# A change to a kernel

A Trainium2 kernel in raw Bass. Each change is traced through the code before it is run; then its result is given, and at the end why.

## The inputs

From the reference program:

~~~python
D_MODEL = 2048
BATCH = 1
SEQ = 512
DEPTH = 1
HEAD_DIM = 64
N_Q_HEADS = 16
N_KV_HEADS = 2
GROUP = N_Q_HEADS // N_KV_HEADS
WINDOW = 128
BLOCK = 128
ROT_DIM = HEAD_DIM // 4
ROPE_THETA = 500000.0
Q_W = N_Q_HEADS * HEAD_DIM
KV_W = N_KV_HEADS * HEAD_DIM
SSM_W = D_MODEL // 2
SSM_GC = 16
SSM_G = SSM_W // SSM_GC
SSM_P = 64
D_FF = 4 * D_MODEL
MIX_W = Q_W + SSM_W
IN_W = Q_W + 2 * KV_W + SSM_W + 2 * D_MODEL
EPS = 1e-6
kernel_name = "hybrid_swa_sink_s5_gated_block"
_drawn_inputs = setup_inputs
def setup_inputs(seed: int = 0) -> dict:
    key = jax.random.key(seed)
    ks = jax.random.split(key, 24)
    f32 = jnp.float32
    nrm = lambda k, shp, s: jax.random.normal(k, shp, f32) * s
    x = jax.random.normal(ks[0], (BATCH, SEQ, D_MODEL), f32)
    gain = lambda k: 1.0 + nrm(k, (DEPTH, D_MODEL), 0.02)
    n_idx = jnp.arange(SSM_P, dtype=f32)
    lam_re = -0.5 + nrm(ks[9], (DEPTH, SSM_G, SSM_P), 0.01)
    lam_im = jnp.pi * n_idx[None, None, :] + nrm(ks[10], (DEPTH, SSM_G, SSM_P), 0.01)
    log_dt = jax.random.uniform(ks[11], (DEPTH, SSM_G), f32, math.log(1e-3), math.log(1e-1))
    return {
        "x": x,
        "norm_mix_pre": gain(ks[1]),
        "norm_mix_post": gain(ks[2]),
        "norm_mlp_pre": gain(ks[3]),
        "norm_mlp_post": gain(ks[4]),
        "w_in": nrm(ks[5], (DEPTH, D_MODEL, IN_W), D_MODEL ** -0.5),
        "sinks": nrm(ks[6], (DEPTH, N_Q_HEADS), 0.5),
        "lam_re": lam_re,
        "lam_im": lam_im,
        "log_dt": log_dt,
        "b_re": nrm(ks[12], (DEPTH, SSM_G, SSM_P, SSM_GC), (2 * SSM_GC) ** -0.5),
        "b_im": nrm(ks[13], (DEPTH, SSM_G, SSM_P, SSM_GC), (2 * SSM_GC) ** -0.5),
        "c_re": nrm(ks[14], (DEPTH, SSM_G, SSM_GC, SSM_P), (2 * SSM_P) ** -0.5),
        "c_im": nrm(ks[15], (DEPTH, SSM_G, SSM_GC, SSM_P), (2 * SSM_P) ** -0.5),
        "d_skip": nrm(ks[16], (DEPTH, SSM_G, SSM_GC), 1.0),
        "w_glu": nrm(ks[17], (DEPTH, SSM_W, 2 * SSM_W), SSM_W ** -0.5),
        "w_branch": nrm(ks[18], (DEPTH, MIX_W, D_MODEL), (MIX_W // 2) ** -0.5),
        "w_out": nrm(ks[19], (DEPTH, D_MODEL, D_MODEL), D_MODEL ** -0.5),
        "w_up": nrm(ks[20], (DEPTH, D_MODEL, D_FF), D_MODEL ** -0.5),
        "w_down": nrm(ks[21], (DEPTH, D_FF, D_MODEL), D_FF ** -0.5),
    }
def setup_inputs(seed=0):
    import zlib
    import numpy as np
    out = dict(_drawn_inputs(seed))
    spreads = {}
    factors = {'norm_mix_pre': 2.876,
     'norm_mix_post': 3.72,
     'norm_mlp_pre': 14.307,
     'norm_mlp_post': 52.522,
     'sinks': 6.081,
     'lam_re': 200.0,
     'lam_im': 38.0,
     'log_dt': 39.944,
     'b_re': 52.896,
     'b_im': 52.96,
     'c_re': 52.76,
     'c_im': 53.168}
    for name, (base, spread) in spreads.items():
        noise = np.random.default_rng([zlib.crc32(name.encode()), seed]).standard_normal(out[name].shape)
        drawn = base * np.exp(spread * noise) if base else spread * noise
        out[name] = __import__('jax').numpy.asarray(drawn.astype(out[name].dtype))
    for name, factor in factors.items():
        out[name] = (out[name] * factor).astype(out[name].dtype)
    return out
~~~

## The kernel

This version passes the check below. Parts that the changes do not touch are left out, as marked.

~~~python
from contextlib import ExitStack
import numpy as np
import concourse.bass as bass
from concourse import mybir
F32 = mybir.dt.float32
F32R = mybir.dt.float32r
I32 = mybir.dt.int32
ALU = mybir.AluOpType
ACT = mybir.ActivationFunctionType
AX = mybir.AxisListType.X
P = 128
T = 512
D = 2048
FF = 4 * D
HEAD = 64
N_Q, N_KV = 16, 2
SSM_W, SSM_G, SSM_C, SSM_S = 1024, 64, 16, 64
ROT, THETA = 16, 500000.0
EPS = 1e-6
KT = D // P
CT = SSM_W // P
ST = SSM_G * SSM_S // P
NW = SSM_S * CT
RING = 4
EJ = 8
QC = T // 2
LC = QC // 2
N_SSM0, SSM_PER = 37, 7
NPOW = 9
TT_N = T // P
U_Q, U_U, U_GATE = 0, 20, 36
U_GLU, U_BR, U_OUT, U_UP = 100, 116, 148, 180
N_GROUP = FF // 512
N_UNIT = U_UP + 8 * N_GROUP
# ... lines 35 to 40 stand in the diff
WIN = 192
LOG2E = 1.4426950408889634
LN2_HI, LN2_LO = 0.693359375, -2.12194440e-4
MAGIC = 12582912.0
EXP_COEF = [1 / 5040., 1 / 720., 1 / 120., 1 / 24., 1 / 6., 0.5, 1.0]
TWO_PI = (6.28125, 0.00193500518798828125, 3.0199159819e-7)
PI_SAFE = 3.1415925
class Count:
    def __init__(self, sem):
        self.sem, self.n, self.turn, self.per = sem, 0, None, 0
    def value(self):
        return self.n if self.turn is None else self.turn * self.per + self.n
    def enter(self, turn, first, per):
        self.turn, self.per, self.at = turn, per, self.n
        self.n -= first * per
    def leave(self, first, end):
        done = self.n + first * self.per - self.at
        assert done == self.per, f"{self.sem}: {done} a turn, {self.per} given"
        self.n = self.at + (end - first) * self.per
        self.turn, self.per = None, 0
# ... lines 61 to 66 stand in the diff
    base = (nc.sbuf_base + 31) // 32 * 32
    def at(name, shape, kib, dt=F32):
        return nc.alloc_sbuf_tensor_at(name, [P] + shape, dt, offset=base + int(kib * 1024))
    RAW = at("w_raw", [RING, 4, 256], 0)
    WH = at("w_hi", [RING, 4, 256], 16, F32R)
    WL = at("w_lo", [RING, 4, 256], 32, F32R)
    HH = at("h_hi", [KT, T], 48, F32R)
    HL = at("h_lo", [KT, T], 80, F32R)
    YH = at("y_hi", [CT, T], 144, F32R)
    YL = at("y_lo", [CT, T], 160, F32R)
    OSH = at("o_ssm_hi", [CT, T], 80, F32R)
    OSL = at("o_ssm_lo", [CT, T], 96, F32R)
    ML = at("m_lo", [KT, T], 144, F32R)
    XT = at("x", [KT, T], 112)
    U = at("u", [CT, T], 112)
    Q = at("q", [8, T], 128)
    MH = at("m_hi", [KT, T], 112, F32R)
    NPB = 12
    PB = at("probs", [NPB, 2, 256], 144)
    PTB = at("probs_t", [2, 2, 4, P], 168)
    ROPE = at("rope", [2, T], 168)
    KV = at("kv_raw", [2, T], 172)
# ... lines 89 to 107 left out
    CST = [at(f"c_stage{k}", [2, 4, 2, 32], kib) for k, kib in enumerate((188.75, 202.5))]
    E = [at(f"rotation{k}", [4, 2, LC], kib) for k, kib in enumerate((191, 170.125))]
    PT = [at("rotation_tmp0", [2 * T // 2], 202.5), at("rotation_tmp1", [T], 164.125)]
    UHL = at("u_hi_lo", [2, T], 174.125, F32R)
    V = at("states", [2, 4, 2, QC + 2], 144)
    M0 = at("prod_cos", [2, QC], 160.125)
    M1 = at("prod_sin", [2, QC], 162.125)
    GS = at("gate_stage", [2, T], 178.125)
    BW = [at(f"b_weights{k}", [2, 2, 2, P], kib) for k, kib in enumerate((195, 166.125))]
    OAH = at("o_attn_hi", [CT, T], 48, F32R)
    OAL = at("o_attn_lo", [CT, T], 64, F32R)
    SG = at("glu_gate", [T], 176)
    OT = at("glu_out", [T], 178)
    GA = at("gate_attn", [2, T], 180)
    GB = at("gate_ssm", [2, T], 184)
    TA = at("branch_attn", [2, T], 188)
    TB = at("branch_sum", [2, T], 192)
    Z = at("mixed", [TT_N, D], 80)
    HL2 = at("h2_lo", [2, KT, 2 * P], 80, F32R)
    HH2 = at("h2_hi", [2, KT, 2 * P], 48, F32R)
    HH2F = at("x1_squares_unused", [D], 152)
    JUNK = at("squares_unused", [TT_N, T], 72)
# ... lines 130 to 135 stand in the diff
    WHD = [at(f"wd_hi{k}", [4, T], kib, F32R) for k, kib in enumerate((16, 24, 64))]
    WLD = [at(f"wd_lo{k}", [4, T], kib, F32R) for k, kib in enumerate((32, 40, 191))]
    ACC = at("mlp_acc", [2, 7, 2, T], 48)
    AF = [at(f"a_first_group{k}", [4, 2, 256], kib) for k, kib in enumerate((112, 120, 128, 136, 168, 104))]
    AS = [at(f"a_second_group{k}", [3, 2, 256], kib) for k, kib in enumerate((144, 150, 156, 162, 176, 182))]
    PLAIN = [at(f"wd_plain{k}", [4, T], kib) for k, kib in enumerate((128, 136, 168, 104))]
    X1F = [at(f"x1_back{t}", [D], kib) for t, kib in enumerate((144, 152, 160, 176))]
    G3 = at("gain_row_last", [D], 0)
    JUNK2 = at("final_squares_unused", [2, T], 8)
    DG = at("rstd_diagonal", [TT_N, P], 192)
    RSTD = at("rstd", [T], 199)
    IDENT = at("ident", [P], 201)
    ONES = at("ones", [P], 202)
    RSTD2 = at("rstd_mlp", [T], 202.5)
    G1C = at("gain_row", [T], 204.5)
    SSQ = at("row_square_sums", [TT_N, 4], 206.5)
    ROW = at("row_scalars", [8, TT_N], 206.5625)
    PW = at("powers", [NPOW, 2, ST], 204.5)
    MAG = at("decay_squared", [ST], 206.75)
    GAIN = at("gain", [4, KT], 206.875)
    COLS = at("cols", [32], 207.125)
    CY = at("carry", [6, 4], 207.25)
# ... lines 158 to 164 left out
    with ExitStack() as ctx:
        main = ctx.enter_context(nc.psum_tensor("main", [P, 4, T], F32))
        side = ctx.enter_context(nc.psum_tensor("side", [P, 4, T], F32))
        def sem(name):
            return ctx.enter_context(nc.semaphore(name))
        raw_landed = [sem(f"raw_landed{s}") for s in range(RING)]
        hi_ready, lo_ready, unit_done = sem("hi_ready"), sem("lo_ready"), sem("unit_done")
# ... lines 172 to 193 left out
            sem("bu_done"), sem("bu_read"), sem("state_ready"),
            sem("c_done"), sem("y_read"), sem("y_ready"))
        c_landed, bs_landed, gate_ready, gate_stored = (
            [sem("c_landed0"), sem("c_landed1")], sem("bs_landed"), sem("gate_ready"), sem("gate_stored"))
        rot_ready, pool_step, start_ready = sem("rot_ready"), sem("pool_step"), sem("start_ready")
        coef_ready, coef_turned, rows_ready, coef_stored, coef_landed = (
            sem("coef_ready"), sem("coef_turned"), sem("rows_ready"), sem("coef_stored"), sem("coef_landed"))
        ca_ready, bst_ready, cb_done, cbt_ready = (
            sem("ca_ready"), sem("bst_ready"), sem("cb_done"), sem("cbt_ready"))
        yh_ready, yl_ready, oah_ready, oal_ready = (
            sem("yh_ready"), sem("yl_ready"), sem("oah_ready"), sem("oal_ready"))
        sig_ready, osh_ready, osl_ready = sem("sig_ready"), sem("osh_ready"), sem("osl_ready")
        ga_landed, gb_landed, br_ready, mh_ready, ml_ready = (
            sem("ga_landed"), sem("gb_landed"), sem("br_ready"), sem("mh_ready"), sem("ml_ready"))
        sq_ready, row_done, row_std, x1_ready, x1_stored = (
            sem("sq_ready"), sem("row_done"), sem("row_std"), sem("x1_ready"), [sem(f"x1_stored{t}") for t in range(TT_N)])
        xr_landed, g1_landed, g3_landed = (
            [sem(f"xr_landed{t}") for t in range(TT_N)], sem("g1_landed"), sem("g3_landed"))
        turned, h2h_ready, h2l_ready, row_mixed = (
            sem("turned"), sem("h2h_ready"), sem("h2l_ready"), sem("row_mixed"))
        x1sq_ready, diag_ready, spread_done, rstd2_ready = (
            sem("x1sq_ready"), sem("diag_ready"), sem("spread_done"), sem("rstd2_ready"))
# ... lines 216 to 224 stand in the diff
        x1_back, out_ready, out_stored = sem("x1_back"), sem("out_ready"), sem("out_stored")
        dve_step = sem("dve_step")
        def x1_count(t, k):
            whole = t + 1 if t % 2 == 0 else t + k // 4 + 1
            return whole + 3 * (t // 2)
        def out_banks(i):
            return main if i % 2 else side
        S11, S12, S21, S22, S4, S5, S7 = range(7)
        FIRST = ((0, 3, S21), (1, 2, S5), (2, 1, S22), (3, 0, S12))
        SECOND = ((0, 2, S4), (1, 1, S7), (2, 0, S11))
        def is_first(s):
            return PASSES[s // PER][2]
        def column_of(s):
            return PASSES[s // PER][1]
        def pair_of(s):
            return PASSES[s // PER][0] * PER + s % PER
        def products_of(s):
            return FIRST if is_first(s) else SECOND
        def opens(s):
            p = s // PER
            return p == 0 or PASSES[p - 1][1:] != PASSES[p][1:]
        def closes(s):
            p = s // PER
            return s % PER == PER - 1 and (p + 1 == len(PASSES) or PASSES[p + 1][1:] != PASSES[p][1:])
        first_at, n_done, n_closed = [], [], 0
        for s in range(N_SET):
            first_at.append(n_closed)
            n_done.append(2 * sum(not closes(x) for x in range(s)))
            n_closed += len(products_of(s)) if closes(s) else 0
        N_PROD, N_DONE = n_closed, 2 * sum(not closes(x) for x in range(N_SET))
        def first_product(s):
            return first_at[s]
        def is_fresh(s):
            return PASSES.index(next(p for p in PASSES if p[1:] == PASSES[s // PER][1:])) in (s // PER, s // PER - 1) and s < 5 * PER
# ... lines 259 to 265 stand in the diff
        raw_sets = [s for s in range(N_SET) if is_first(s) or not is_early(s)]
        def third_of(s):
            return seconds.index(s)
        def raw_of(s):
            return raw_sets.index(s)
        def used(s, half):
            if s >= N_SET:
                return wd_done, N_DONE + 2 * (s - N_SET) + half + 1
            if closes(s):
                return prod_done, first_product(s) + (2 if half == 0 else len(products_of(s)))
            return wd_done, n_done[s] + half + 1
        def weights_of(s):
            return slice(0, 3) if is_first(s) else slice(1, 4)
        def set_buffer(s):
            return (s % 2, s % 2, s % 2, s % 2, 2, 0)[max(0, s - N_SET + 2)] if s >= N_SET else s % 2
        def pair_sums(s):
            raw = RAWD[raw_of(s) % 3]
            return TS[s % 2], raw, raw[:, slice(1, 3) if is_first(s) else slice(0, 2)]
        def set_part(s, half):
            if s >= N_SET:
                return PLAIN[s - N_SET][:, 2 * half:2 * half + 2]
            if half == (1 if is_first(s) else 0):
                return TS[s % 2][:]
            return RAWD[raw_of(s) % 3][:, 1:3] if is_first(s) else T3[third_of(s) % 2][:].unsqueeze(1)
        def part_ops(s, half):
            return slice(2 * half, 2 * half + (1 if half and s < N_SET and not is_first(s) else 2))
# ... lines 292 to 316 left out
        def _(sp):
            for h, landed in enumerate((first_raw, raw_landed[0])):
                sp.dma_start(RAW[:, 0, 2 * h:2 * h + 2],
                             wstream[0].rearrange("p (k m) -> p k m", k=4)[:, 2 * h:2 * h + 2]).then_inc(landed, 16)
            for k in (2, 3):
                sp.dma_start(XT[:, k], xT[k]).then_inc(x_first[k], 16)
            for n in range(1, RING):
                if n >= 2:
                    sp.wait_ge(*x_pair(n))
                sp.dma_start(RAW[:, n], wstream[n].rearrange("p (k m) -> p k m", k=4)).then_inc(raw_landed[n], 16)
            with sp.Fori(1, N_UNIT // RING) as i:
                for s in range(RING):
                    sp.wait_ge(lo_ready, (i - 1) * RING + s + 1)
                    sp.dma_start(RAW[:, s], wstream[i * RING + s].rearrange("p (k m) -> p k m", k=4)
                                 ).then_inc(raw_landed[s], 16)
            for n, s in enumerate(raw_sets):
                if n == 0:
                    sp.wait_ge(lo_ready, N_UNIT - 4)
                elif n < 3:
                    sp.wait_ge(lo_ready, N_UNIT - 3 + n)
                else:
                    x = raw_sets[n - 3]
                    if not is_early(x):
                        sp.wait_ge(wd_sum, summed.index(x) + 1)
                    if is_first(x):
                        sp.wait_ge(wd_lo, 2 * x + 1)
                    else:
                        sp.wait_ge(wd_third, thirds.index(x) + 1)
                if n == PER:
                    sp.wait_ge(a_stored, 16 * N_PAIR)
                    sp.wait_ge(unit_done, N_UNIT)
                    for kk in (4, 5):
                        sp.dma_start(AF[kk][:], a_dram[kk][:, 0:4]).then_inc(ax_landed[kk], 16)
                if n == PER + 3:
                    for kk in (4, 5):
                        sp.dma_start(AS[kk][:], a_dram[kk][:, 4:7]).then_inc(ay_landed[kk], 16)
                r, w = slice(1 if is_early(s) else 0, 3), weights_of(s)
                sp.dma_start(RAWD[n % 3][:, r], wdown[column_of(s), pair_of(s)][:, w.start + r.start:w.stop]
# ... lines 355 to 361 stand in the diff
                sp.dma_start(X1F[t][:], x1_dram[t]).then_inc(x1_back, 16)
            n = 0
            for t, parts in enumerate((1, 1, 1, 2)):
                for cb in range(2):
                    x = (first_rows, scaled_rows)[cb](t)
                    for c in range(parts):
                        n += 1
                        sp.wait_ge(out_ready, n)
                        r = slice(c * (2 // parts), (c + 1) * (2 // parts))
                        sp.dma_start(out[t][:, cb * 1024 + r.start * T:cb * 1024 + r.stop * T].rearrange("p (n c) -> p n c", c=T),
                                     x[:, r]).then_inc(out_stored, 16)
            sp.wait_ge(out_stored, 16 * n)
        @block.gpsimd
        def _(pool):
            nc.gpsimd.memset(ONES[:], 1.0).then_inc(ones_set, 1)
            for k in range(3):
                pool.dma_start(tmp[k][:], params[k]).then_inc(par_landed, 16)
            for r in range(2, KT // 2):
                if r < 5:
                    pool.wait_ge(x_first[r - 1], 16)
                else:
                    pool.wait_ge(*x_pair(r - 3))
# ... lines 384 to 396 left out
            for q in range(4):
                for g in range(2):
                    r = 32 * q + 16 * g
                    pool.dma_start(CW[r:r + 16].rearrange("p k (c s) -> p k c s", c=CT),
                                   coef_dram[:, :, q, g].unsqueeze(0).to_broadcast([16, 4, CT, SSM_S])
# ... lines 402 to 407 left out
            ptt = nc.gpsimd.tensor_tensor
            def rotation(c):
# ... lines 410 to 414 left out
                while n < LC:
                    k = n.bit_length()
                    pr, pi = (PW[:, k, x, tiles].unsqueeze(2).unsqueeze(3).to_broadcast([P, 4, 2, n]) for x in range(2))
                    by_sin = PT[min(c, 1)][:, 0:8 * n].rearrange("p (q r j) -> p q r j", q=4, r=2)
                    ptt(rot[:, :, :, n:2 * n], rot[:, :, :, 0:n], pr, ALU.mult)
                    plink(ptt(by_sin, rot[:, :, :, 0:n], pi, ALU.mult))
                    ptt(rot[:, :, 0, n:2 * n], rot[:, :, 0, n:2 * n], by_sin[:, :, 1], ALU.subtract)
                    ins = ptt(rot[:, :, 1, n:2 * n], rot[:, :, 1, n:2 * n], by_sin[:, :, 0], ALU.add)
# ... lines 423 to 437 left out
            def coef(k, c, width):
                x = AST[:, k, 4 * c:4 * c + 4]
                if width == 1:
                    return x.unsqueeze(2).to_broadcast([P, 4, 32])
                return x.unsqueeze(2).unsqueeze(3).to_broadcast([P, 4, 2, 32])
            def c_by_a(c):
# ... lines 444 to 446 left out
                ptt(ca, raw, coef(2, c, 2), ALU.mult)
                plink(ptt(t, raw, coef(3, c, 2), ALU.mult))
                ptt(ca[:, :, 0], ca[:, :, 0], t[:, :, 1], ALU.subtract)
                ptt(ca[:, :, 1], ca[:, :, 1], t[:, :, 0], ALU.add).then_inc(ca_ready, 1)
                pool.wait_ge(ca_ready, c + 1)
            def b_by_state(c):
# ... lines 453 to 456 left out
                ptt(BS[:, :, 0], BSR[:, :, 0], coef(0, c, 1), ALU.mult)
                ptt(BS[:, :, 1], BSR[:, :, 1], coef(4, c, 1), ALU.mult)
                plink(ptt(t, BSR[:], coef(1, c, 2), ALU.mult))
                ptt(BS[:, :, 0], BS[:, :, 0], t[:, :, 1], ALU.subtract)
                ptt(BS[:, :, 1], BS[:, :, 1], t[:, :, 0], ALU.subtract).then_inc(bst_ready, 1)
# ... lines 462 to 487 left out
            def load_gain(b):
                pool.dma_start(G1C[:], gain_rows[0:1, b * T:b * T + T].to_broadcast([P, T])).then_inc(g1_landed, 16)
            def load_x(t):
                pool.dma_start(XR[t][:], x_rows[t]).then_inc(xr_landed[t], 16)
            load_gain(0)
            for t in range(3):
                load_x(t)
            for b in range(1, 4):
                pool.wait_ge(bank_read, B_OUT + b)
                load_gain(b)
            pool.wait_ge(unit_done, U_OUT + 28)
            load_x(3)
            def block_sums(k):
                pool.wait_ge(a_ready, k + 1)
                ptt(OPS[:, 4:6], OPS[:, 1:3], OPS[:, 0:1].to_broadcast([P, 2, 256]), ALU.subtract)
                ptt(OPS[:, 6], OPS[:, 1], OPS[:, 3], ALU.subtract)
                ptt(OPS[:, 7:9], OPS[:, 0:3:2], OPS[:, 3:4].to_broadcast([P, 2, 256]), ALU.subtract).then_inc(sums_ready, 1)
            def store_blocks(k, n):
                pool.wait_ge(ops_lo, k + 1)
                pool.dma_start(a_dram[k][:, 0:n], STG[:, 0:n].bitcast(F32)).then_inc(a_stored, 16)
            def third_sum(s):
                n = third_of(s)
                raw = RAWD[raw_of(s) % 3]
                pool.wait_ge(wd_landed[raw_of(s) % 3], 16 * (raw_of(s) // 3 + 1))
# ... lines 512 to 517 stand in the diff
                x = ACC[:, 0, i]
# ... lines 519 to 529 stand in the diff
        @block.scalar
        def _(act):
            def hi(n, s, turns):
                act.wait_ge(raw_landed[s], turns * 16 + 16)
                if not isinstance(n, int) or n >= RING:
                    act.wait_ge(unit_done, n - (RING - 1))
                nc.scalar.activation(WH[:, s], RAW[:, s], ACT.Copy).then_inc(hi_ready, 1)
            def unit(n0, j, i=0, per=0):
                hi(i * per + (n0 + j), (n0 + j) % RING, i * (per // RING) + (n0 + j) // RING)
            act.dma_start(GAIN[:], gains.rearrange("p (a k) -> p a k", a=4)).then_inc(small_landed, 16)
            for k in range(2):
                act.dma_start(XT[:, k], xT[k]).then_inc(x_first[k], 16)
            def h_hi(ks):
                for k in ks:
                    if k < 4:
                        act.wait_ge(x_first[k], 16)
                    elif k % 2 == 0:
                        act.wait_ge(*x_pair(k // 2))
                    nc.scalar.activation(HH[:, k], XT[:, k], ACT.Copy, scale=GAIN[:, 0, k:k + 1]).then_inc(xh_ready, 1)
            def x_square(n):
                if n >= 2:
                    act.wait_ge(xsum_step, 1)
                nc.scalar.activation(SQX[:, n % 2], XT[:, 4 * n:4 * n + 4], ACT.Square).then_inc(xsq_ready, 1)
# ... lines 553 to 556 left out
            act.wait_ge(raw_landed[0], 16)
# ... lines 558 to 809 left out
            def plain_hi(k):
                act.wait_ge(a_ready, k + 1)
                if k >= 1:
                    act.wait_ge(a_stored, 16 * k)
                if k < N_PAIR - 2:
                    nc.scalar.activation(STG[:, 0:7:6, 0], OPS[:, 0:4:3], ACT.Copy).then_inc(ops_hi, 1)
                else:
                    nc.scalar.activation(STG[:, 0:4, 0], OPS[:, 0:4], ACT.Copy).then_inc(ops_hi, 1)
            def sums_hi(k):
                if k < N_PAIR - 2:
                    act.wait_ge(sums_ready, k + 1)
                    nc.scalar.activation(STG[:, 1:6, 0], OPS[:, 4:9], ACT.Copy).then_inc(ops_hi, 1)
            def load_first(k):
                act.wait_ge(a_stored, 16 * (k + 1))
                act.dma_start(AF[k % PER][:], a_dram[k][:, 0:4]).then_inc(ax_landed[k % PER], 16)
            def load_second(k):
                act.wait_ge(a_stored, 16 * (k + 1))
                act.dma_start(AS[k % PER][:], a_dram[k][:, 4:7]).then_inc(ay_landed[k % PER], 16)
            plain_hi(0)
            for h in range(1, N_GROUP):
                for j in range(8):
                    unit(U_UP + 8 * h, j)
                    if h == 1 and j == 0:
                        sums_hi(0)
                    if j in (1, 5):
# ... lines 835 to 841 stand in the diff
                if s < 2:
                    act.wait_ge(unit_done, N_UNIT - 3 + 2 * s + half)
                elif s == N_SET + 2:
                    act.wait_ge(block_ready, 8)
                elif s == N_SET + 3:
                    act.wait_ge(*used(N_SET, half))
# ... lines 848 to 858 stand in the diff
            down_hi(0, 0)
            down_hi(0, 1)
            down_hi(1, 0)
            down_hi(1, 1)
            plain_hi(N_PAIR - 1)
            def first_copy(s, j):
                k = first_product(s) + j
                act.wait_ge(prod_done, k + 1)
                nc.scalar.activation(ACC[:, column_of(s), products_of(s)[j][2]], prod_banks(k), ACT.Copy
                                     ).then_inc(prod_read, 1)
            for s in range(N_SET + 2):
                n = len(products_of(s)) if s < N_SET and closes(s) and is_fresh(s) else 0
                for half, js in enumerate((range(0, min(2, n)), range(2, n))):
                    for j in js:
                        first_copy(s, j)
                    down_hi(s + 2, half)
                if s < N_SET and s // (2 * PER) % 2 == 1:
                    k = (s // (4 * PER) + 1) * PER + s % PER
                    if is_first(s) and k < N_PAIR:
                        load_first(k)
                    elif not is_first(s) and k < N_PAIR - 2:
                        load_second(k)
# ... lines 881 to 907 left out
        def _(v):
# ... lines 909 to 917 left out
            def lo(n, s):
                v.wait_ge(hi_ready, n + 1)
                tt(WL[:, s], RAW[:, s], WH[:, s].bitcast(F32), ALU.subtract).then_inc(lo_ready, 1)
            def unit(n0, j, i=0, per=0):
                lo(i * per + (n0 + j), (n0 + j) % RING)
            def pair(b):
                return main[:, 2 * (b % 2):2 * (b % 2) + 2]
            def both(ap):
                return ap.unsqueeze(1).to_broadcast([P, 2, T])
            def h_lo(ks):
                for k in ks:
                    v.wait_ge(xh_ready, k + 1)
                    stt(out=HL[:, k], in0=XT[:, k], scalar=GAIN[:, 0, k:k + 1],
                        in1=HH[:, k].bitcast(F32), op0=ALU.mult, op1=ALU.subtract).then_inc(xl_ready, 1)
# ... lines 932 to 983 left out
            def coefficients_end():
# ... lines 985 to 990 left out
                link(tt(A[10], A[10], A[9], ALU.subtract))
# ... lines 992 to 999 left out
            def b_bar():
# ... lines 1001 to 1008 left out
                link(tt(br, br, t1, ALU.subtract))
                link(tt(bi, bi, cr, ALU.mult))
                link_to(tt(bi, bi, t2, ALU.add), bb_ready, 1)
            def b_even():
# ... lines 1013 to 1020 left out
                tt(er, er, t1, ALU.subtract)
                link_to(tt(ei, ei, t2, ALU.add), b1_ready, 1)
            def powers(part):
                t1, t2 = A[8], A[9]
                for k in range(1, 5) if part == 1 else range(5, NPOW):
# ... lines 1026 to 1028 left out
                    tt(PW[:, k, 0], t1, t2, ALU.subtract)
                    link(stt(out=PW[:, k, 1], in0=c_, scalar=2.0, in1=s_, op0=ALU.mult, op1=ALU.mult))
            def rotation_start(part):
# ... lines 1032 to 1034 left out
                for k in (0, 1) if part == 0 else range(2, EJ.bit_length() - 1):
# ... lines 1036 to 1039 left out
                    pr = PW[:, k + 1, 0].unsqueeze(2).to_broadcast([P, ST, n])
                    pi = PW[:, k + 1, 1].unsqueeze(2).to_broadcast([P, ST, n])
                    tt(t1, er, pr, ALU.mult)
                    link(tt(t2, ei, pi, ALU.mult))
                    link(tt(E0[:, :, 0, n:2 * n], t1, t2, ALU.subtract))
# ... lines 1045 to 1077 left out
            def mask_scores(a):
# ... lines 1079 to 1083 left out
                mask = mask.unsqueeze(1).to_broadcast([P, 2, r.stop - r.start])
                return stt(out=probs(a % NPB, a // 4), in0=side[:, 0:2, r],
                           scalar=HEAD ** -0.5, in1=mask, op0=ALU.mult, op1=ALU.min).then_inc(scores_read, 1)
            def maxima(g, half):
                v.wait_ge(scores_read, 4 * g + 2 * half + 2)
                a = (4 * g + 2 * half) % NPB
                mx = MX[:, g % 2, 4 * half:4 * half + 4].rearrange("p (a h) -> p a h", a=2)
# ... lines 1091 to 1095 left out
            def maxima_done(g):
# ... lines 1097 to 1099 left out
                tt(SMK[:, g % 2], sinks, mx, ALU.subtract)
# ... lines 1101 to 1114 left out
            def b_lo(k):
                v.wait_ge(bh_ready, k + 1)
                x, e = ((BB, 1), (BE, 0))[k]
                link_to(tt(BC[:, :, 1, e], x[:], BC[:, :, 0, e].bitcast(F32), ALU.subtract), bl_ready, k + 1)
# ... lines 1119 to 1122 left out
            tt(WL[:, 0, 0:2], RAW[:, 0, 0:2], WH[:, 0, 0:2].bitcast(F32), ALU.subtract).then_inc(first_lo, 1)
# ... lines 1124 to 1126 left out
            tt(WL[:, 0, 2:4], RAW[:, 0, 2:4], WH[:, 0, 2:4].bitcast(F32), ALU.subtract).then_inc(lo_ready, 1)
# ... lines 1128 to 1180 left out
            def rotate_in(c, q):
                s = c * 4 + q
                e, x = E[c % 2], V[:, c % 2, q]
                cos_, nsin = (e[:, q, r].unsqueeze(1).to_broadcast([P, 4, LC]) for r in range(2))
# ... lines 1185 to 1197 left out
                tt(x[:, 0, 1:1 + QC], M0[:, 0], M1[:, 1], ALU.subtract)
                mark(tt(x[:, 1, 1:1 + QC], M0[:, 1], M1[:, 0], ALU.add))
            def scans(c):
                x = V[:, c % 2]
                def scan(q, r, k, first):
                    a = x[:, q, r, 1 + k * LC:1 + (k + 1) * LC]
                    m = MAG[:, 4 * c + q:4 * c + q + 1].to_broadcast([P, LC])
# ... lines 1205 to 1217 left out
                link(tt(CY[:, 5], CY[:, 2], CY[:, 3], ALU.subtract))
# ... lines 1219 to 1222 left out
            def rotate_back(c, q):
                s = c * 4 + q
                e, x = E[c % 2], V[:, c % 2, q]
                cos_, nsin = (e[:, q, r].unsqueeze(1).unsqueeze(1).to_broadcast([P, 2, 2, LC]) for r in range(2))
# ... lines 1227 to 1234 left out
                tt(x[:, 1, 1:1 + QC], M1[:, 0], M0[:, 1], ALU.subtract).then_inc(state_ready, 1)
# ... lines 1236 to 1248 left out
            def u_lo(c):
                v.wait_ge(uh_ready, c + 1)
                tt(UHL[:, 1].rearrange("p (two j) -> p two j", two=2), U[:, c].rearrange("p (j two) -> p two j", two=2),
                   UHL[:, 0].bitcast(F32).rearrange("p (two j) -> p two j", two=2), ALU.subtract).then_inc(ul_ready, 1)
            def y_lo(c):
                v.wait_ge(yh_ready, c + 1)
                tt(YL[:, c], U[:, c], YH[:, c].bitcast(F32), ALU.subtract).then_inc(yl_ready, 1)
# ... lines 1256 to 1294 left out
            def glu_lo(b):
                v.wait_ge(osh_ready, b + 1)
                link_to(tt(OSL[:, b], OT[:], OSH[:, b].bitcast(F32), ALU.subtract), osl_ready, b + 1)
            for j in range(2, 16):
# ... lines 1299 to 1305 left out
                if j in (4, 6):
                    for k in range(2 * j - 8, 2 * j - 4):
                        v.wait_ge(oah_ready, k + 1)
                        tt(OAL[:, k], Q[:, k], OAH[:, k].bitcast(F32), ALU.subtract).then_inc(oal_ready, 1)
# ... lines 1310 to 1318 left out
            def branch_lo(p):
                v.wait_ge(mh_ready, p + 1)
                t = bass.ds(p * 2, 2)
                link_to(tt(ML[:, t], TB[:], MH[:, t].bitcast(F32), ALU.subtract), ml_ready, p + 1)
# ... lines 1323 to 1374 left out
            def h2_lo(p, c):
# ... lines 1376 to 1378 left out
                for i in range(2):
                    k = 2 * c + i
                    ins = stt(out=HL2[:, p, k], in0=side[:, c % 4, 2 * i * P:2 * i * P + 2 * P],
                              scalar=GAIN[:, 2, k:k + 1], in1=HH2[:, p, k].bitcast(F32),
                              op0=ALU.mult, op1=ALU.subtract)
# ... lines 1384 to 1418 left out
            def plain_lo(k):
                if k < N_PAIR - 2:
                    v.wait_ge(ops_hi, 2 * k + 1)
                    tt(STG[:, 0:7:6, 1], OPS[:, 0:4:3], STG[:, 0:7:6, 0].bitcast(F32), ALU.subtract)
                else:
                    v.wait_ge(ops_hi, N_PAIR - 1 + k)
                    link_to(tt(STG[:, 0:4, 1], OPS[:, 0:4], STG[:, 0:4, 0].bitcast(F32), ALU.subtract), ops_lo, k + 1)
            def sums_lo(k):
                if k < N_PAIR - 2:
                    v.wait_ge(ops_hi, 2 * k + 2)
                    link_to(tt(STG[:, 1:6, 1], OPS[:, 4:9], STG[:, 1:6, 0].bitcast(F32), ALU.subtract), ops_lo, k + 1)
# ... lines 1430 to 1453 left out
            def two_sums(s):
                o, raw, pair_ = pair_sums(s)
                one = raw[:, 0:1] if is_first(s) else raw[:, 2:3]
                v.wait_ge(wd_landed[raw_of(s) % 3], 16 * (raw_of(s) // 3 + 1))
                if s >= 2:
                    v.wait_ge(wd_lo, 2 * s - 2)
                elif s == 1:
                    v.wait_ge(lo_ready, N_UNIT)
                tt(o[:], one.to_broadcast([P, 2, T]), pair_, ALU.add).then_inc(wd_sum, 1)
            def down_lo(s, half):
                v.wait_ge(wd_hi, 2 * s + half + 1)
                r, b = part_ops(s, half), set_buffer(s)
                tt(WLD[b][:, r], set_part(s, half), WHD[b][:, r].bitcast(F32), ALU.subtract).then_inc(wd_lo, 1)
            def gather(s, j):
                k, slot = first_product(s) + j, products_of(s)[j][2]
                o = ACC[:, column_of(s), slot]
# ... lines 1470 to 1472 left out
            COMBINE = ((S22, S12, ALU.add), (S22, S21, ALU.subtract), (S12, S5, ALU.add), (S22, S11, ALU.add),
                       (S21, S4, ALU.add), (S11, S4, ALU.add), (S11, S7, ALU.add), (S11, S5, ALU.subtract))
            def combine(cb, i):
                o, y, op = COMBINE[i]
                x = ACC[:, cb]
                v.wait_ge(prod_read, N_PROD - (7 if cb == 0 else 0) - (3 if i < 3 else 0))
                if i:
                    v.wait_ge(block_ready, 8 * cb + i)
                tt(x[:, o], x[:, o], x[:, y], op).then_inc(block_ready, 1)
            if not is_early(0):
                two_sums(0)
            down_lo(0, 0)
            if not is_early(1):
# ... lines 1486 to 1488 left out
            if not is_early(2):
                two_sums(2)
            up(N_PAIR - 1)
            down_lo(1, 1)
            plain_lo(N_PAIR - 1)
            for s in range(N_SET):
                if s + 3 < N_SET and not is_early(s + 3):
                    two_sums(s + 3)
                n = len(products_of(s)) if closes(s) and not is_fresh(s) else 0
                for half, js in enumerate((range(0, min(n, 2)), range(2, n))):
                    for j in js:
                        gather(s, j)
                    down_lo(s + 2, half)
                p, kk = s // PER - (len(PASSES) - 4), s % PER
                if p in (1, 3) and kk < 3:
                    combine(p // 2, kk)
                if p == 2 and kk < 5:
                    combine(0, 3 + kk)
            for half in range(2):
                down_lo(N_SET + 2, half)
            for i in range(3, 8):
                combine(1, i)
            for half in range(2):
                down_lo(N_SET + 3, half)
# ... lines 1513 to 1524 left out
            def rows_out(t, cb, r=slice(0, 2)):
                x = (first_rows, scaled_rows)[cb](t)[:, r]
                y = X1F[t][:, cb * 1024 + r.start * T:cb * 1024 + r.stop * T].rearrange("p (n c) -> p n c", c=T)
# ... lines 1528 to 1556 left out
            for cb in range(2):
                for c in range(2):
                    rows_out(t, cb, slice(c, c + 1))
        @block.tensor
        def _(pe):
            mm = nc.tensor.matmul
            def product(n, s, banks, m0, xh, xl, k0, first, last, between=None, ready=None, halves=False):
                if halves:
                    pe.wait_ge(first_lo, 1)
                else:
                    pe.wait_ge(lo_ready, n + 1)
                for k in range(4):
                    if halves and k == 2:
                        pe.wait_ge(lo_ready, n + 1)
# ... lines 1571 to 1606 left out
            def attention(slot, k):
                for g in group_of(slot, N_SLOT0 + 3) if k == 0 else ():
# ... lines 1609 to 1616 left out
                    else:
                        for h in range(2):
# ... lines 1619 to 1623 left out
                            for b, d in enumerate(heads):
                                mm(outs[b], wide[b][:, d], PTB[:, b, 0, :, q], start=True, stop=False)
                            for b, d in enumerate(heads):
# ... lines 1627 to 1676 left out
            def bu(c):
# ... lines 1678 to 1689 left out
                for r in range(2):
                    for e in range(2):
                        for k, (wp, up_) in enumerate(((0, 0), (1, 0), (0, 1))):
# ... lines 1693 to 1697 left out
            def cb(c):
# ... lines 1699 to 1724 left out
            for n in range(U_GATE, U_GLU):
# ... lines 1726 to 1731 left out
                for c in ssm_at(n, 4):
                    cb(c)
# ... lines 1734 to 1757 left out
            def product_rows(n, s, banks, xh, xl, k0, first, last):
                pe.wait_ge(lo_ready, n + 1)
# ... lines 1760 to 1798 left out
            for t in range(TT_N):
                for j in range(4):
                    if t == 0:
                        pe.wait_ge(lo_ready, n0 + j + 1)
# ... lines 1803 to 1807 left out
                    elif j == 3:
# ... lines 1809 to 1812 left out
            def half_product(p, j):
                pe.wait_ge(lo_ready, U_UP + j + 1)
# ... lines 1815 to 1835 left out
            for h in range(N_GROUP):
                for j in range(4 if h == 0 else 0, 8):
                    if h == 0 and j == 4:
                        pe.wait_ge(bank_read, B_UP)
                    elif j % 4 == 0:
# ... lines 1841 to 1851 left out
            def down_product(s, j, o):
                kk = s % PER
                op, a, _ = products_of(s)[j]
                x = (AF if is_first(s) else AS)[kk].bitcast(F32R)
                for q in range(2):
                    ins = down_mm(o[:, q], x, a, slice(q * P, q * P + P), WHD[s % 2][:, op], WLD[s % 2][:, op],
                                  kk == 0 and opens(s), closes(s))
                return ins
            for s in range(N_SET):
                n = len(products_of(s))
                for j in range(n):
                    k = first_product(s) + j
                    if j in (0, 2):
                        pe.wait_ge(wd_lo, 2 * s + j // 2 + 1)
                    if j == 0 and s // PER % 4 < 2:
                        pe.wait_ge((ax_landed if is_first(s) else ay_landed)[s % PER], 16 * (s // (4 * PER) + 1))
                    if s % PER == 0 and opens(s) and k >= 4:
                        pe.wait_ge(prod_read, k - 3)
                    elif s % PER == 0 and opens(s) and k >= 2:
# ... lines 1871 to 1874 left out
                    elif j in (1, n - 1):
# ... lines 1876 to 1881 left out
            s = N_SET
            pe.wait_ge(ax_landed[0], 16 * (N_ROUND + 1))
            for kh in range(2):
                pe.wait_ge(wd_lo, 2 * s + kh + 1)
# ... lines 1886 to 1892 left out
            pe.wait_ge(wd_lo, 2 * s + 4)
# ... lines 1894 to 1898 left out
            pe.wait_ge(wd_lo, 2 * s + 8)
            for t in range(TT_N):
                for n in range(2):
                    if n == 0:
                        pe.wait_ge(prod_read, N_PROD + t + 1)
                    for kk in range(2):
                        for kh in range(2):
                            ins = plain(s + 2 + kk, kh, 2 * (t // 2) + n, t % 2, plain_banks(t)[:, n],
                                        kk + kh == 0, kk + kh == 2)
# ... lines 1908 to 1921 left out
def stream(w_in, w_glu, w_branch, w_out, w_up):
# ... lines 1923 to 1938 left out
    assert len(g) == N_UNIT
    return np.stack(g)
def down_sets(w):
    t = w.reshape(N_PAIR, 2, P, 2, 2, T)
# ... lines 1943 to 1946 left out
def shape_constants():
    half = ROT // 2
    inv = np.float32(THETA) ** (-np.arange(half, dtype=np.float32) * np.float32(2.0) / np.float32(ROT))
    ang = np.arange(T, dtype=np.float32)[None, :] * inv[:, None].astype(np.float32)
    cos, sin = np.ones((P, T), np.float32), np.zeros((P, T), np.float32)
    for h in (0, HEAD):
        for d in range(half):
            for e in (d, d + half):
# ... lines 1955 to 1966 left out
def padded_c(re, im):
    out = np.zeros((CT, 2, SSM_S, 4, 2, 2, SSM_C), np.float32)
    for r, c in enumerate((re, im)):
# ... lines 1970 to 1973 left out
def b_by_states(re, im):
    out = np.zeros((CT, 2, SSM_S, 4, 2, 2, SSM_C), np.float32)
    for r, b in enumerate((re, im)):
# ... lines 1977 to 1980 left out
def kernel(**inputs):
# ... lines 1982 to 1990 left out
    arrays = {
        "wstream": stream(one["w_in"], one["w_glu"], one["w_branch"], one["w_out"], one["w_up"]),
        "wdown": down_sets(one["w_down"]),
# ... lines 1994 to 2008 left out
    args = [nc.dram_tensor(k, v.shape, mybir.dt.from_np(v.dtype), kind="ExternalInput").ap()
            for k, v in arrays.items()]
    out = nc.dram_tensor("out_t", (TT_N, P, D), F32, kind="ExternalOutput").ap()
# ... lines 2012 to 2014 left out
~~~

## The check

Each version is built for the chip and then run in the instruction-level simulator with its race detector on. The run must end, and the outputs must be finite and agree with the reference within bounds. A version can fail by a data race, a semaphore race, a deadlock, NaN or inf, wrong values, a read of memory that it has not written, or a refusal by the build. The simulator fills memory that was never written with NaN and refuses most reads of bytes that still belong to an earlier tile.

## Change 1, to the kernel above

~~~diff
--- before.py
+++ after.py
@@ -35,6 +35,8 @@
 N_PAIR = FF // 256
 N_ROUND, PER, N_SET = 5, 6, 120
 PASSES = [(r,) + p for r in range(N_ROUND) for p in ((0, True), (0, False), (1, True), (1, False))[::-1 if r % 2 else 1]]
+EARLY = [(0, 0, k) for k in range(3)] + [(r, cb, 3) for r in range(4) for cb in range(2) if r + cb]
+EARLY += [(1, 0, 0), (2, 0, 0)] + [(4, cb, k) for cb in range(2) for k in range(PER)]
 B_GATE, B_GLU, B_BR, B_OUT, B_UP = 9, 25, 33, 49, 53
 B_END = B_UP + N_PAIR
 N_SLOT0 = 24
@@ -61,6 +63,7 @@
 def build(nc, wstream, wdown, xT, x_rows, gains, gain_rows, params, b_rows, b_state, c_pad, consts, cols, out):
     gate_dram = nc.dram_tensor("gate_scratch", [16, P, 2 * T], F32, kind="Internal").ap()
     a_dram = nc.dram_tensor("a_scratch", [N_PAIR, P, 7, 2, 256], F32, kind="Internal").ap()
+    sums_dram = nc.dram_tensor("weight_sums", [len(EARLY), P, 5, T], F32, kind="Internal").ap()
     x1_dram = nc.dram_tensor("x1_scratch", [TT_N, P, D], F32, kind="Internal").ap()
     b_dram = nc.dram_tensor("b_scratch", [P, CT, 2, 2, 2, SSM_S], F32, kind="Internal").ap()
     coef_dram = nc.dram_tensor("coef_scratch", [4, CT, 4, 2, SSM_S], F32, kind="Internal").ap()
@@ -130,6 +133,8 @@
     XR = [at(f"x_rows{t}", [D], kib) for t, kib in enumerate((176, 184, 192, 112))]
     OPS = at("a_blocks", [9, 256], 168)
     STG = at("a_blocks_hi_lo", [7, 2, 256], 177, F32R)
+    SRAW = [at(f"early_raw{k}", [4, T], kib) for k, kib in enumerate((112, 120))]
+    SSUM = [at(f"early_sums{k}", [5, T], kib) for k, kib in enumerate((128, 138))]
     RAWD = [at(f"wd_raw{k}", [3, T], kib) for k, kib in enumerate((191, 0, 6))]
     TS = [at(f"wd_sums{k}", [2, T], kib) for k, kib in enumerate((197, 12))]
     T3 = [at(f"wd_third{k}", [T], kib) for k, kib in enumerate((204.5, 188))]
@@ -216,9 +221,12 @@
         a_ready, sums_ready, ops_hi, ops_lo, a_stored = (
             sem("a_ready"), sem("sums_ready"), sem("ops_hi"), sem("ops_lo"), sem("a_stored"))
         ax_landed, ay_landed = [sem(f"ax_landed{k}") for k in range(PER)], [sem(f"ay_landed{k}") for k in range(PER)]
-        wd_landed, plain_landed = [sem(f"wd_landed{k}") for k in range(3)], [sem(f"plain_landed{k}") for k in range(4)]
+        wd_landed = [sem(f"wd_landed{k}") for k in range(3)]
         wd_sum, wd_third, wd_hi, wd_lo, wd_done = (
             sem("wd_sum"), sem("wd_third"), sem("wd_hi"), sem("wd_lo"), sem("wd_done"))
+        early_landed, early_stored = (
+            [sem("early_landed0"), sem("early_landed1")], [sem("early_stored0"), sem("early_stored1")])
+        early_ready = sem("early_ready")
         prod_done, prod_read, block_ready = sem("prod_done"), sem("prod_read"), sem("block_ready")
         tail_done, row_sum, fsq_ready, scaled, fb_ready, fstd_ready = (
             sem("tail_done"), sem("row_sum"), sem("fsq_ready"), sem("scaled"), sem("fb_ready"), sem("fstd_ready"))
@@ -259,7 +267,7 @@
         def prod_banks(k):
             return (side if k % 4 < 2 else main)[:, 2 * (k % 2):2 * (k % 2) + 2]
         def is_early(s):
-            return False
+            return (PASSES[s // PER][0], column_of(s), s % PER) in EARLY
         seconds = [s for s in range(N_SET) if not is_first(s)]
         summed = [s for s in range(N_SET) if not is_early(s)]
         thirds = [s for s in seconds if not is_early(s)]
@@ -355,7 +363,7 @@
                              ).then_inc(wd_landed[n % 3], 16)
             sp.wait_ge(prod_done, N_PROD - 3)
             for s in range(4):
-                sp.dma_start(PLAIN[s][:], wdown[s // 2, N_PAIR - 2 + s % 2]).then_inc(plain_landed[s], 16)
+                sp.dma_start(PLAIN[s][:], wdown[s // 2, N_PAIR - 2 + s % 2]).then_inc(raw_landed[s], 16)
             sp.wait_ge(prod_done, N_PROD)
             sp.dma_start(G3[:], gain_rows[1:2].to_broadcast([P, D])).then_inc(g3_landed, 16)
             for t in range(TT_N):
@@ -512,6 +520,35 @@
                 if n >= 2:
                     pool.wait_ge(wd_lo, 2 * seconds[n - 2] + 2)
                 ptt(T3[n % 2][:], raw[:, 0], raw[:, 1], ALU.subtract).then_inc(wd_third, 1)
+            def load_sums(s):
+                u = EARLY.index((PASSES[s // PER][0], column_of(s), s % PER))
+                if s == 1:
+                    pool.wait_ge(lo_ready, N_UNIT)
+                elif s >= 2:
+                    pool.wait_ge(wd_lo, 2 * s - 2)
+                pool.dma_start(TS[s % 2][:], sums_dram[u][:, 0:2] if is_first(s) else sums_dram[u][:, 2:4]
+                               ).then_inc(early_landed[s % 2], 16)
+                if not is_first(s):
+                    n = third_of(s)
+                    if n >= 2:
+                        pool.wait_ge(wd_lo, 2 * seconds[n - 2] + 2)
+                    pool.dma_start(T3[n % 2][:], sums_dram[u][:, 4]).then_inc(early_stored[n % 2], 16)
+            def early_load(n):
+                r, cb, kk = EARLY[n]
+                if n >= 2:
+                    pool.wait_ge(early_ready, n - 1)
+                pool.dma_start(SRAW[n % 2][:], wdown[cb, r * PER + kk]).then_inc(early_landed[n % 2], 16)
+            def early_sums(n):
+                b12, b11, b21, o = SRAW[n % 2][:, 0:1], SRAW[n % 2][:, 1:3], SRAW[n % 2][:, 3:4], SSUM[n % 2]
+                pool.wait_ge(early_landed[n % 2], 16 * (n // 2 + 1))
+                if n >= 2:
+                    pool.wait_ge(early_stored[n % 2], 16 * (n // 2))
+                ptt(o[:, 0:2], b12.to_broadcast([P, 2, T]), b11, ALU.add)
+                ptt(o[:, 2:4], b21.to_broadcast([P, 2, T]), b11, ALU.add)
+                ptt(o[:, 4], SRAW[n % 2][:, 1], SRAW[n % 2][:, 2], ALU.subtract).then_inc(early_ready, 1)
+            def early_store(n):
+                pool.wait_ge(early_ready, n + 1)
+                pool.dma_start(sums_dram[n], SSUM[n % 2][:]).then_inc(early_stored[n % 2], 16)
             def by_gain(i):
                 pool.wait_ge(fsq_ready, 2 * i + 2)
                 pool.wait_ge(g3_landed, 16)
@@ -519,11 +556,25 @@
                 ptt(x, x, G3[:, i % 2 * T:i % 2 * T + T].unsqueeze(1).to_broadcast([P, 2, T]), ALU.mult).then_inc(scaled, 1)
             for k in range(N_PAIR - 2):
                 block_sums(k)
+                if k == 0:
+                    early_load(0)
+                    early_load(1)
+                if 1 <= k <= len(EARLY):
+                    early_sums(k - 1)
+                    early_store(k - 1)
+                    if k + 1 < len(EARLY):
+                        early_load(k + 1)
                 store_blocks(k, 7)
-            for k in range(N_PAIR - 2, N_PAIR):
-                store_blocks(k, 4)
-            for s in range(N_SET):
-                if not is_first(s):
+            store_blocks(N_PAIR - 2, 4)
+            for b in range(2):
+                pool.wait_ge(early_stored[b], 16 * ((len(EARLY) + 1 - b) // 2))
+            load_sums(0)
+            load_sums(1)
+            store_blocks(N_PAIR - 1, 4)
+            for s in range(2, N_SET):
+                if is_early(s):
+                    load_sums(s)
+                elif not is_first(s):
                     third_sum(s)
             for i in range(4):
                 by_gain(i)
@@ -835,7 +886,10 @@
                         plain_hi(2 * h - 1 + j // 4)
                     if j in (2, 6):
                         sums_hi(2 * h - 1 + j // 4)
-                    if h == 4 and j >= 4:
+                    if h == 14 and j == 4:
+                        for b in range(2):
+                            act.wait_ge(early_stored[b], 16 * ((len(EARLY) + 1 - b) // 2))
+                    if h == 14 and j >= 4:
                         load_first(j - 4)
                         load_second(j - 4)
             def down_hi(s, half):
@@ -848,11 +902,16 @@
                 else:
                     act.wait_ge(*used(s - 2, half))
                 if s >= N_SET:
-                    act.wait_ge(plain_landed[s - N_SET], 16)
+                    act.wait_ge(raw_landed[s - N_SET], 16 * (N_UNIT // RING + 1))
+                elif half == (1 if is_first(s) else 0) and is_early(s):
+                    act.wait_ge(early_landed[s % 2], 16 * len(EARLY) // 2 + 16 * sum(is_early(x) for x in range(s % 2, s + 1, 2)))
                 elif half == (1 if is_first(s) else 0):
                     act.wait_ge(wd_sum, summed.index(s) + 1)
                 elif half == 0:
                     act.wait_ge(wd_landed[raw_of(s) % 3], 16 * (raw_of(s) // 3 + 1))
+                elif is_early(s):
+                    n = third_of(s)
+                    act.wait_ge(early_stored[n % 2], 16 * len(EARLY) // 2 + 16 * sum(is_early(seconds[x]) for x in range(n % 2, n + 1, 2)))
                 else:
                     act.wait_ge(wd_third, thirds.index(s) + 1)
                 nc.scalar.activation(WHD[set_buffer(s)][:, part_ops(s, half)], set_part(s, half), ACT.Copy).then_inc(wd_hi, 1)
~~~

### Trace

1. Hunks in order.
 - EARLY: 3 + 7 + 2 + 12 = 24 triples (r, cb, k).
 - DRAM `sums_dram` [24, P, 5, T].
 - `SRAW` at 112–128 KiB; `SSUM` at 128–148 KiB.
 - Semaphores: `plain_landed` (4) removed; `early_landed` (2), `early_stored` (2) and `early_ready` (1) added.
 - `is_early` becomes real, which changes `raw_sets`, `summed` and `thirds`.
 - `PLAIN` loads count on `raw_landed[s]`.
 - Pool gains `load_sums`, `early_load`, `early_sums`, `early_store`, and its main loops are reordered.
 - ScalarE moves the `AF`/`AS` loads from h == 4 to h == 14 behind `early_stored`, and `down_hi` gets new waits.

2. Early production, first trips. At k=0, `early_load(0)` and `early_load(1)` go to SRAW[0] and SRAW[1] on separate semaphores. At k=1, `early_sums(0)` waits `early_landed[0]` 16, writes SSUM[0] and raises `early_ready` to 1; the store waits 1; `early_load(2)` waits `early_ready` 1, so SRAW[0] has been read. At k=3, `early_sums(2)` waits `early_landed[0]` 32 and `early_stored[0]` 16, so SSUM[0] has drained. At k=24, n=23 waits landed[1] 16*12=192 and stored[1] 176. Could two DMAs in flight fill one count? Load n+2 needs `early_ready` n+1, which follows the full wait on load n; store n+2 follows the wait on store n. One is in flight per semaphore, as the Trainium skill's DMA page demands, since partial increments of two DMAs can mix. Final counts are 192 on all four.

3. Values. `weights_of` gives first sets rows 0–2 and second sets rows 1–3. First sums are row 0 + rows 1:3; second sums are row 3 + rows 1:3; the third is row 1 − row 2. `early_sums` forms the same with b12, b11 and b21, in columns 0:2, 2:4 and 4, and `load_sums` reads those columns. One triple serves both the first and second passes. The operands are SBUF only, legal for GpSimd.

4. Is 112–148 KiB free when `early_load(0)` is issued? `MH` (112–144) and `ML` (144–176) are read by TensorE before the up products; `block_sums(0)` waits `a_ready` 1, which follows an up product. Matmuls complete in program order by the skill's TensorE page, so those reads are over. XR[3] (112–120) is the sensitive one: `x1_stored[3]` must be waited on by something ahead of `a_ready`. Those lines are left out. Passing code overwrites XR[0] with OPS/STG from the first up block, and AF[0] overwrote 112 from ScalarE with no printed wait of its own, so a store wait sits in the unseen earlier stretch; whether it orders Pool too cannot be read here. This remains open.

5. Handover to AF/AS. AF[0..3] use 112–144 and AS[0] uses 144–150. ScalarE at h=14, j=4 waits both `early_stored` at 16*((25-b)//2)=192, so every SRAW read and SSUM store is finished. Can that wait hang? Store 23 is issued at k=24; `plain_hi(27)` at h=14, j=1 already waited `a_stored` 16*27, i.e. Pool past k=26. No cycle.

6. TS loads. `load_sums(0)` fills TS[0] (197–201) after `store_blocks(30)`; `load_sums(1)` fills TS[1] (12–16, RAW slot 3) after `lo_ready` N_UNIT = 308, so slot 3 is consumed. DRAM reads follow both `early_stored` waits. Later `load_sums(s)` waits `wd_lo` 2s−2, covering both halves of set s−2.

7. Deadlock at the seam? ScalarE's `down_hi(0,1)` and `down_hi(1,1)` precede `plain_hi(31)`, so Pool must issue loads 0 and 1 before `store_blocks(31)`; it does. `store_blocks(30)` needs `plain_lo(30)`, whose ScalarE partner runs at h=15, j=5, needing `a_stored` 480 from k=29. The placement of `plain_lo(30)` is unprinted, but it follows that loop's pattern.

8. Does T3[1] (188–190) overlap STG (177–191) in time? The old `third_sum(7)` waited a raw load behind `a_stored` 16*32; `load_sums(7)` does not. It waits `wd_lo` 12, hence `down_hi(5)`, hence `plain_hi(31)`, which waited `a_stored` 16*31. The last seven-block store (k=29) is done, and `store_blocks(31,4)` reads only 177–185. The bytes are free.

9. ScalarE's new waits. Set 0: `early_landed[0]` 192+… for half 1 is 208, after one load. Set 6 (second, early): TS on landed[0] counts sets 0, 2, 6 = 240; T3[0] on `early_stored[0]` 208. Reuse by n+2 waits `wd_lo` 2*seconds[n]+2, so again one DMA per count. Last set 119: both parities keep order by s.

10. SP with the sparse list: raw n=6 is s=9 and n=9 is s=12. Does the AS[4] load at n == 9 come too late for set 10? It waits on raw n−3=6, set 9: `wd_sum` and `wd_third` for set 9. `two_sums(9)` needs `wd_lo` 16 (sets 0–7); `third_sum(9)` needs `wd_lo` 16. `down_hi(7)` needs only set 5 products. None depends on set 10. AF[4] at n=6 still waits only set 3. In general raw_sets[n−3] ≤ s−3, so the steady state advances. For an early first set, RAWD rows 1:3 alone load, and only `wd_lo` 2x+1 guards their reuse; its sole readers are half 0.

11. PLAIN: `raw_landed[s]` ends at 77*16 (one initial load plus Fori 1..76; slot 0's other half counts on `first_raw`). The wait is 16*(77+1), met only by the plain load. Net semaphores grow by one; the total cannot be formed from printed lines.

12. Counts, orders and values close. The riskiest new access is `early_load(0)` over XR[3], held by `pool.wait_ge(a_ready, k + 1)` subject to unseen lines; next is T3[1] over STG, held by `plain_hi(31)`'s `a_stored` wait. The forecast is a pass, with a data race on XR[3] as the remaining doubt.

Verdict before the run: it passes the check (chance of passing: 80 in 100).

### Result

The version passed the check. It also gave the right result on a Trainium2 chip.

## Why change 1 passed

A near version deadlocked:

~~~text
DeadlockException: Deadlock detected!
simulate(): machine quiescent with 10 timeline(s) still parked — deadlock:
  Core 0: DVE waits for ACT, ACT waits for PL, PL waits for DVE.
  The program has branches, so an instruction said to be still to come may never run.
  Core 0: DVE is stuck at I-6922 (TensorTensor, kernel.py:1523): wd_hi (Sem234) is 1 and must be >= 2. ACT I-3387 (Activation, kernel.py:915) would add 1, but ACT is stuck at it; 246 more instructions would add to it.
[cut]
~~~

From that version to this one:

~~~diff
--- before.py
+++ after.py
@@ -566,9 +566,11 @@
                         early_load(k + 1)
                 store_blocks(k, 7)
-            for k in range(N_PAIR - 2, N_PAIR):
-                store_blocks(k, 4)
+            store_blocks(N_PAIR - 2, 4)
             for b in range(2):
                 pool.wait_ge(early_stored[b], 16 * ((len(EARLY) + 1 - b) // 2))
-            for s in range(N_SET):
+            load_sums(0)
+            load_sums(1)
+            store_blocks(N_PAIR - 1, 4)
+            for s in range(2, N_SET):
                 if is_early(s):
                     load_sums(s)
~~~

The change could most easily break at the seam where Pool passes from block stores to weight sums. ScalarE runs `down_hi(0, 1)` before `plain_hi(N_PAIR - 1)`. With set 0 early, half 1 waits for `early_landed[0]` at 192 + 16 = 208, so it needs the transfer of `load_sums(0)`. Set 1 behaves the same way.

`store_blocks(N_PAIR - 1, 4)` waits for `ops_lo` 32, which VectorE raises in `plain_lo(31)`, after `plain_hi(31)`. Both sums must therefore be issued on Pool before that store. The lines `load_sums(0)` and `load_sums(1)`, placed between the two four-block stores, do this.

The near version put every `load_sums` after both stores. Its message shows VectorE with `wd_hi` at 1 of 2: `down_hi(0, 0)` ran and `down_hi(0, 1)`, likely the instruction on which ACT is stuck, did not. ACT waits for PL, likely at `early_landed[0]`; PL waits for DVE, likely at `ops_lo` 32. The two `load_sums` calls, moved ahead of the last store, break exactly this cycle.

The rule comes from code and message: each engine's printed order, with its waits, must leave no cycle.

The trace in hindsight. Step 7 decided it: it asks about the seam and names the two loads that must precede `store_blocks(31)`, which is the cycle the near version shows. Step 12 nevertheless ranks other accesses as riskiest.

Step 4, "no printed wait of its own", is false: `load_first` has `act.wait_ge(a_stored, 16 * (k + 1))`, although that wait does not name the XR[3] store. Step 10, "`AF[4]` at n=6 still waits only set 3", is false: at n = 6 SP also waits for `a_stored` 512 and `unit_done` 308. Step 10, "`down_hi(7)` needs only set 5 products", is false too: set 7 is early, so its halves also wait on `early_landed[1]` and `early_stored[1]`.

Step 4's doubt over XR[3] rested on left-out lines; the check reported no race there, while the protecting line stays unseen. Step 7 guessed the place of `plain_lo(30)`, and the run ended without deadlock.

To carry over. When a load that another engine awaits moves onto a queue that also issues stores, check that the load is issued ahead of any store whose own wait depends on that engine's later instructions.
